# A change to a kernel

A Trainium2 kernel in raw Bass. Each change is traced through the code before it is run; then its result is given, and at the end why.

## The inputs

From the reference program:

~~~python
D_MODEL = 1024
BATCH = 1
SEQ = 256
DEPTH = 2
CHUNK = 64
HEAD_DIM = 64
N_Q_HEADS = 8
N_KV_HEADS = 2
ATTN_WIDTH = N_Q_HEADS * HEAD_DIM
KV_WIDTH = N_KV_HEADS * HEAD_DIM
WINDOW = 128
WINDOW_CHUNKS = WINDOW // CHUNK
ROPE_DIM = HEAD_DIM // 4
ROPE_THETA = 500000.0
CONV_WIDTH = D_MODEL // 2
CONV_KERNEL = 31
SSM_WIDTH = D_MODEL // 2
SSM_GROUP = 16
SSM_GROUPS = SSM_WIDTH // SSM_GROUP
SSM_STATE = 64
N_BRANCH = 3
D_FF = -(-8 * D_MODEL // (3 * 256)) * 256
EPS = 1e-6
DT_MIN = 1e-3
DT_MAX = 1e-1
NEG_INF = -1e30
OFF_K = ATTN_WIDTH
OFF_V = OFF_K + KV_WIDTH
OFF_CA = OFF_V + KV_WIDTH
OFF_CB = OFF_CA + CONV_WIDTH
OFF_SU = OFF_CB + CONV_WIDTH
OFF_G = OFF_SU + SSM_WIDTH
IN_WIDTH = OFF_G + N_BRANCH * D_MODEL
kernel_name = "hybrid_swa_conformer_s5_adaln_trunk"
~~~

The reference program's inputs, by name, type and shape:

~~~text
x: float32 [1, 256, 1024]
c: float32 [1, 1024]
positions: int32 [1, 256]
w_mod: float32 [2, 1024, 6144]
b_mod: float32 [2, 6144]
norm1_g: float32 [2, 1024]
w_in: float32 [2, 1024, 5376]
attn_sinks: float32 [2, 8]
w_attn_o: float32 [2, 512, 1024]
conv_dw_w: float32 [2, 31, 512]
conv_dw_b: float32 [2, 512]
conv_ln_g: float32 [2, 512]
conv_ln_b: float32 [2, 512]
conv_pw_w: float32 [2, 512, 1024]
ssm_a_re: float32 [2, 32, 64]
ssm_a_im: float32 [2, 32, 64]
ssm_log_dt: float32 [2, 32]
ssm_b_re: float32 [2, 32, 64, 16]
ssm_b_im: float32 [2, 32, 64, 16]
ssm_c_re: float32 [2, 32, 16, 64]
ssm_c_im: float32 [2, 32, 16, 64]
ssm_d: float32 [2, 512]
ssm_glu_a: float32 [2, 512, 1024]
ssm_glu_b: float32 [2, 512, 1024]
w_out: float32 [2, 1024, 1024]
norm2_g: float32 [2, 1024]
w_ffn_in: float32 [2, 1024, 5632]
w_ffn_out: float32 [2, 2816, 1024]
final_norm_g: float32 [1024]
~~~

## The kernel

This version passes the check below. Parts that the changes do not touch are left out, as marked.

~~~python
from contextlib import ExitStack
import numpy as np
import concourse.bass as bass
from concourse import mybir
ALU = mybir.AluOpType
ACT = mybir.ActivationFunctionType
F32 = mybir.dt.float32
F32R = mybir.dt.float32r
I32 = mybir.dt.int32
AX_X = mybir.AxisListType.X
P = 128
D = 1024
T = 256
DEPTH = 2
DK = D // P
# ... lines 16 to 18 left out
CHUNK = 64
# ... lines 20 to 23 left out
CT = CW // P
ST = 16
# ... lines 26 to 30 left out
ROPE_DIM = 16
# ... lines 32 to 41 left out
R_BMOD, R_N1, R_N2, R_DWB, R_LNG, R_LNB, R_D, R_ARE, R_AIM, R_FIN, R_C = 0, 48, 56, 64, 68, 72, 76, 80, 96, 112, 120
M_SH1, M_SC1, M_G1, M_SH2, M_SC2, M_G2 = 0, 8, 16, 24, 32, 40
def block_names():
# ... lines 45 to 49 left out
    for n in range(FK // 2):
        names += [("fg", n), ("fu", n)]
        if n:
            names += [("fo", n - 1)]
    return names + [("fo", FK // 2 - 1)]
# ... lines 55 to 66 stand in the diff
CONV_NORM_AT = 17
MOD_AT = {5 + n: (1, n) for n in range(DK)} | {14 + n: (2, n) for n in range(DK)}
NEXT_MOD_AT = {AT[("fg", 1)] + 3 * n: (0, n) for n in range(DK)}
# ... lines 70 to 75 stand in the diff
def lo_engine(i):
    return "pool" if NAMES[i][0] not in ("wo", "fg", "fu", "fo") else "dve"
# ... lines 78 to 90 left out
    count, slot_of, landed, after = [0] * N_RAW, {}, {}, {}
# ... lines 92 to 105 left out
UNIT_OF = [(l, i, n) for l in range(DEPTH) for i in range(NB) if NAMES[i][0] != "fo" for n in range(N_UNITS.get(NAMES[i][0], 1))]
# ... lines 107 to 109 left out
        self.sem, self.n = sem, 0
# ... lines 111 to 114 left out
def trunk(nc, A, out):
    with ExitStack() as ctx:
        def sb(name, shape, dt=F32):
            return ctx.enter_context(nc.sbuf_tensor(name, shape, dt))
        def sem(name):
            return ctx.enter_context(nc.semaphore(name))
        bank = [ctx.enter_context(nc.psum_tensor(f"bank{n}", [P, 512], F32)) for n in range(8)]
        b_mod, b_y = bank[2], bank[3]
        b_bu = [bank[4], bank[5]]
        b_s, b_t = bank[6], bank[7]
# ... lines 125 to 129 left out
        hhi = sb("hhi", [P, DK, T], F32R)
        hlo = sb("hlo", [P, DK, T], F32R)
# ... lines 132 to 137 left out
        prod = [sb(f"prod{n}", [P, 4, T]) for n in range(2)]
        u_ssm = sb("u_ssm", [P, CT, T])
# ... lines 140 to 143 left out
        kT = sb("kT", [P, T])
        vv = sb("vv", [P, 3, P])
        rtmp = m[:, 0:2, :]
        pr = h[:, 4:6, :].rearrange("p a b -> p (a b)").rearrange("p (t k) -> p t k", t=4)
# ... lines 148 to 154 stand in the diff
        iota = sb("iota", [P, T])
        ident = sb("ident", [P, P])
        ones = sb("ones", [P, P])
        rot = sb("rot", [P, P])
        consts = sb("consts", [P, 16])
# ... lines 160 to 163 left out
        vec = [sb(f"vec{l}", [P, P]) for l in range(DEPTH)]
# ... lines 165 to 167 left out
        modv = sb("modv", [P, 48])
        scale1 = sb("scale1", [P, DK])
        scale2 = sb("scale2", [P, DK])
# ... lines 171 to 176 left out
        bt = uc_flat[:, 0:512].rearrange("p (a s i) -> p a s i", a=2, i=GROUP)
        bsrc = uc_flat[:, 512:1024].rearrange("p (s i) -> p s i", i=2 * GROUP)
# ... lines 179 to 184 stand in the diff
        esink = sb("esink", [P, 4])
        rden = sb("rden", [P, 4])
        posi = modrow[:, 0:T].bitcast(I32)
        s_const, s_const2, s_bc, s_x = sem("const_landed"), sem("late_const_landed"), sem("bc_landed"), sem("x_landed")
        s_rows = [sem(f"rows_landed{l}") for l in range(DEPTH)]
        s_land = [sem(f"raw_landed{n}") for n in range(N_RAW)]
        s_hi, s_unit, s_modused = sem("hi_ready"), sem("unit_ready"), sem("mod_weights_used")
        s_lo = {"pool": sem("lo_ready_pool"), "dve": sem("lo_ready_dve")}
        s_dve, s_act = sem("dve_step"), sem("act_step")
        s_out = sem("out_stored")
        ldt_spread, vec_tr, vec_cp, x_tr, x_cp, silu_c, c_ready = (
            sem(n) for n in "ldt_spread vec_tr vec_cp x_tr x_cp silu_c c_ready".split())
        mod_row, mod_tr, mod_ready = (
# ... lines 198 to 207 stand in the diff
            sem(n) for n in "sigb_ready uc_ready conv_ready csum_ready mean_ready cent_ready csq_ready cvar_ready cstd_ready cnorm_ready csilu_ready c_hi c_lo".split())
        gate_ready, ao_read, cp_read, glsig_ready, gl_read, gl_done = (
            sem(n) for n in "gate_ready ao_read cp_read glsig_ready gl_read gl_done".split())
        x_mid, x_next, silu_ready, act_ready, act_hi, act_lo, ffn_sum = (
            sem(n) for n in "x_mid x_next silu_ready act_ready act_hi act_lo ffn_sum".split())
        prep_exp, prep_ang, prep_mag, prep_arg, prep_sin, bc_src, bc_tr, bc_cp = (
            sem(n) for n in "prep_exp prep_ang prep_mag prep_arg prep_sin bc_src bc_tr bc_cp".split())
        rope_ang, rope_sin, rope_tab, tab_ang, tab_sin, tab_ready = (
            sem(n) for n in "rope_ang rope_sin rope_tab tab_ang tab_sin tab_ready".split())
        fin_ready, fin_tr, fin_cp = (
            sem(n) for n in "fin_ready fin_tr fin_cp".split())
# ... lines 219 to 223 left out
        def _(sp):
            sp.dma_start(ident[:, :], A["c_ident"]).then_inc(s_const, 16)
            sp.dma_start(consts[:, :], A["c_small"]).then_inc(s_const, 16)
# ... lines 227 to 298 left out
        def _(pe):
            mm = nc.tensor.matmul
            def hi_lo(o, w_hi, w_lo, a_hi, a_lo, start, stop):
                mm(o, w_hi, a_hi, start=start, stop=False, skip_group_check=True)
                mm(o, w_hi, a_lo, start=False, stop=False, skip_group_check=True)
                return mm(o, w_lo, a_hi, start=False, stop=stop, skip_group_check=True)
            def unit_bank(l, i, n=0):
                b = l * BANKS + BANK0[i] + n
                if b >= 2:
                    pl, pi, pn = UNIT_OF[b - 2]
# ... lines 309 to 315 stand in the diff
                        "glb": (glsig_ready, 4 * pl + 2 * kn + pn + 1), "gla": (gl_read, 4 * pl + 2 * kn + pn + 1),
                        "wo": (x_mid, 4 * pl + kn + 1), "fg": (silu_ready, NF * pl + kn + 1), "fu": (act_ready, NF * pl + kn + 1),
                    }[kind]
                    pe.wait_ge(done, value)
                return bank[b % 2]
            def mod_block(l, ng, k):
# ... lines 322 to 325 left out
                elif k == 0:
                    pe.wait_ge(mod_ready, MOD_NO[item] // DK)
# ... lines 328 to 336 left out
            def mean_square(n):
                if n == 0:
                    pe.wait_ge(s_const2, 16 * 5)
                elif n % 2:
                    pe.wait_ge(y_used, n + 1)
# ... lines 342 to 375 stand in the diff
                    o = (b_s, b_t, b_s)[c]
                    if c == 2:
                        pe.wait_ge(rope_ready, 3 * l + 1)
                    for j in range(2 if c < 2 else 1):
# ... lines 380 to 385 stand in the diff
                p = slice(g * HEAD, (g + 1) * HEAD)
                if r == 0:
                    pe.wait_ge(rope_ready, 3 * l + 3)
                else:
                    pe.wait_ge(ex_ready, n)
                for t in range(4):
# ... lines 392 to 394 left out
                    else:
                        for c in range(2):
                            last = mm(o[c * CHUNK:(c + 1) * CHUNK, :], qT[p, t, P + c * CHUNK:P + (c + 1) * CHUNK],
                                      kT[p, CHUNK * (c + 1):CHUNK * (c + 1) + KEYS], start=(t == 0), stop=(t == 3), skip_group_check=True)
                last.then_inc(sc_ready, 1)
            def probs_t(l, r):
# ... lines 401 to 407 stand in the diff
                    last = nc.tensor.transpose(b_t[:, t * P:(t + 1) * P], pr[:, t, :], ident[:, :])
                last.then_inc(pt_ready, 1)
            def attend(l, r):
                n = 4 * l + r
# ... lines 412 to 419 stand in the diff
                else:
                    for c in range(2):
                        last = mm(o[:, :, c * CHUNK:(c + 1) * CHUNK], vv[:, 1 + c, p], pT[:, :, c * CHUNK:(c + 1) * CHUNK],
# ... lines 423 to 432 left out
            def bc_transposes(l, n):
                pe.wait_ge(bc_src, 4 * l + n + 1)
# ... lines 435 to 441 stand in the diff
                last.then_inc(bc_tr, 1)
            def main_block(l, i, mid):
                kind, n = NAMES[i]
                mi = l * NB + i
                W, V = whi[mi % N_HI], wlo[mi % N_LO]
                pe.wait_ge(s_lo[lo_engine(i)], LO_NO[(l, i)] + 1)
# ... lines 448 to 466 stand in the diff
                        pe.wait_ge({"ao": at_lo, "cp": c_lo, "glb": ys_lo}[kind], {"ao": 4 * (l + 1), "cp": l + 1, "glb": l + 1}[kind])
                    for half in range(2):
                        o = unit_bank(l, i, half)
# ... lines 470 to 473 left out
                        last.then_inc(s_unit, 1)
# ... lines 475 to 492 left out
                else:
# ... lines 494 to 500 left out
                    last.then_inc(s_unit, 1)
            pe.wait_ge(s_const, 32)
            for l in range(DEPTH):
# ... lines 504 to 512 left out
                if l == 0:
                    pe.wait_ge(s_x, 32)
                    for k in range(DK):
                        for j in range(2):
                            last = nc.tensor.transpose(bank[4 + k // 2][:, (k % 2) * T + j * P:(k % 2) * T + (j + 1) * P],
                                                       h[:, 4 * j + k // 2, (k % 2) * P:(k % 2 + 1) * P], ident[:, :])
                        if k % 2:
# ... lines 520 to 530 stand in the diff
                        mod_columns(n)
# ... lines 532 to 535 left out
                    if i - 1 in ATTN_AT:
# ... lines 537 to 560 stand in the diff
        @block.gpsimd
        def _(pool):
            for l in range(DEPTH):
                for i in range(NB):
# ... lines 565 to 568 left out
                    if mi >= N_LO:
                        pool.wait_ge(s_unit, used(mi - N_LO))
                    nc.gpsimd.tensor_tensor(wlo[mi % N_LO][:, :], raw[SLOT[("main", l, i)]][:, :], whi[mi % N_HI][:, :].bitcast(F32),
                                            ALU.subtract).then_inc(s_lo["pool"], 1)
        @block.scalar
        def _(act):
            step = Steps(s_act)
            fn = nc.scalar.activation
            def halves(ap):
                return ap.rearrange("p (c t) -> p c t", c=2)
            def hi(mi):
# ... lines 580 to 583 left out
                if mi >= N_HI:
                    act.wait_ge(s_unit, used(mi - N_HI))
                fn(whi[mi % N_HI][:, :], raw[SLOT[item]][:, :], ACT.Copy).then_inc(s_hi, 1)
            def unit(l, i, n=0):
# ... lines 588 to 608 stand in the diff
                    act.wait_ge(mod_tr, n)
                fn(modrow[:, :], b_mod[:, :], ACT.Copy).then_inc(mod_row, 1)
            def prep(l):
                fn(small[:, 0, :], ldv[l][:, :], ACT.Exp).then_inc(prep_exp, 1)
                act.wait_ge(prep_ang, l + 1)
                fn(small[:, 3, :], small[:, 2, :], ACT.Exp).then_inc(prep_mag, 1)
                act.wait_ge(prep_arg, l + 1)
                fn(small[:, 6, :], small[:, 5, :], ACT.Sin)
                fn(small[:, 7, :], small[:, 5, :], ACT.Sin, scale=0.5).then_inc(prep_sin, 1)
            def bc_copy(l, n):
                act.wait_ge(bc_tr, 4 * l + n + 1)
                src = b_y[:, :].rearrange("p (c s) -> p c s", c=CT)
                if n < 2:
                    fn(bl[:, n], src, ACT.Copy).then_inc(bc_cp, 1)
                elif n == 2:
                    fn(cl[:, 0], src, ACT.Copy)
                    fn(cl[:, 1], src, ACT.Copy, scale=-1.0).then_inc(bc_cp, 1)
                else:
                    fn(cl[:, 2], src, ACT.Copy, scale=-1.0).then_inc(bc_cp, 1)
            def table(l, n):
                q = slice(4 * n, 4 * n + 4)
                act.wait_ge(tab_ang, 4 * l + n + 1)
                fn(stab[:, q, :], m[:, :, :], ACT.Sin, scale=2 * PI_LOW)
                fn(ctab[:, q, :], m[:, :, :], ACT.Sin, scale=PI_LOW).then_inc(tab_sin, 1)
# ... lines 633 to 653 left out
            def conv_silu(l):
                act.wait_ge(cvar_ready, l + 1)
                fn(mean[:, :], b_t[:, T:2 * T], ACT.Sqrt, bias=consts[:, 7:8], scale=1.0 / CW).then_inc(cstd_ready, 1)
# ... lines 657 to 661 left out
                act.wait_ge(s_unit, used(l * NB + AT[("ao", 1)]))
                fn(bhi[:, :, :], yc[:, :, :], ACT.Copy).then_inc(c_hi, 1)
            def ssm_hi(l):
                act.wait_ge(y_used, 2 * (l + 1))
                act.wait_ge(s_unit, used(l * NB + AT[("cp", 1)]))
                fn(bhi[:, :, :], ys[:, :, :], ACT.Copy).then_inc(ys_hi, 1)
            def post(l, i):
                kind, n = NAMES[i]
                two = slice(2 * n, 2 * n + 2)
                if kind == "su":
                    fn(u_ssm[:, two, :], halves(unit(l, i)), ACT.Copy).then_inc(u_ready, 1)
# ... lines 673 to 679 stand in the diff
                    fn(tmp[:, :, :], halves(unit(l, i)), ACT.Sigmoid).then_inc(sigb_ready, 1)
                elif kind in ("ga", "gc", "gs"):
                    b = unit(l, i)
                    if kind != "ga":
                        act.wait_ge(ao_read if kind == "gc" else cp_read, 4 * l + n + 1)
                    fn(gate[:, two, :], halves(b), ACT.Sigmoid).then_inc(gate_ready, 1)
                elif kind == "glb":
                    for half in range(2):
                        b = unit(l, i, half)
                        if n:
                            act.wait_ge(gl_read, 4 * l + half + 1)
                        fn(prod[half][:, 0:2, :], halves(b), ACT.Sigmoid).then_inc(glsig_ready, 1)
                elif kind == "fg":
# ... lines 693 to 696 left out
                    fn(gate[:, a:a + 2, :], halves(b), ACT.Silu).then_inc(silu_ready, 1)
                elif kind == "fu":
                    act.wait_ge(act_ready, l * NF + n + 1)
                    if n >= 2:
                        act.wait_ge(s_unit, used(l * NB + AT[("fo", n - 2)]))
                    a = 2 * (n % 2)
                    fn(bhi[:, a:a + 2, :], gate[:, a:a + 2, :], ACT.Copy).then_inc(act_hi, 1)
            act.wait_ge(vec_cp, 1)
            fn(cact[:, :], vec[0][:, R_C:R_C + DK], ACT.Silu).then_inc(silu_c, 1)
            for n in range(4):
                act.wait_ge(x_tr, n + 1)
                fn(x[:, 2 * n:2 * n + 2, :], halves(bank[4 + n][:, :]), ACT.Copy).then_inc(x_cp, 1)
# ... lines 709 to 712 left out
                bc_copy(0, n)
# ... lines 714 to 725 stand in the diff
                    for n in mod_ends_at(l, i):
# ... lines 727 to 733 left out
                    if i == CONV_NORM_AT:
# ... lines 735 to 741 stand in the diff
                            prep(l + 1)
                        if i - 1 in BC_AT:
# ... lines 744 to 758 stand in the diff
                    act.wait_ge(stat_ready, 2 * DEPTH + 1)
                fn(h[:, 2 * n:2 * n + 2, :], halves(bank[4 + n][:, :]), ACT.Copy).then_inc(fin_cp, 1)
        @block.vector
        def _(dve):
            step = Steps(s_dve)
            V = nc.vector
            def then(ins):
                dve.wait_ge(s_dve, step(ins))
            def bcast(ap, n):
                return ap.rearrange("p (a o) -> p a o", o=1).to_broadcast([ap.shape[0], ap.shape[1], n])
            def rows4(ap, n):
                return ap.rearrange("p (o t) -> p o t", o=1).to_broadcast([P, n, T])
# ... lines 771 to 780 left out
            def unit(l, i, n=0):
                dve.wait_ge(s_unit, l * UNITS + UNIT0[i] + n + 1)
                return bank[(l * BANKS + BANK0[i] + n) % 2][:, :]
# ... lines 784 to 845 left out
            def table(l, n):
                k = prod[0][:, :, :]
                if l or n:
                    dve.wait_ge(tab_sin, 4 * l + n)
                then(V.tensor_tensor(m[:, :, :], rows4(iota[:, :], 4), bcast(small[:, 9, 4 * n:4 * n + 4], T), ALU.mult))
                then(V.tensor_scalar(k, m[:, :, :], ROUND, None, ALU.add))
                then(V.tensor_scalar(k, k, ROUND, None, ALU.subtract))
                V.tensor_tensor(m[:, :, :], m[:, :, :], k, ALU.subtract).then_inc(tab_ang, 1)
            def table_cos(l, n):
                q = slice(4 * n, 4 * n + 4)
                dve.wait_ge(tab_sin, 4 * l + n + 1)
                then(V.tensor_tensor(ctab[:, q, :], ctab[:, q, :], ctab[:, q, :], ALU.mult))
                then(V.tensor_scalar(ctab[:, q, :], ctab[:, q, :], -2.0, 1.0, ALU.mult, ALU.add))
            def mod_vectors(l, ng):
# ... lines 860 to 862 left out
                V.tensor_tensor(modv[:, c0:c0 + 16].rearrange("p (q j) -> p j q", q=4), b_mod[:, 0:16].rearrange("p (j q) -> p j q", q=4),
                                vec[l][:, c0:c0 + 16].rearrange("p (q j) -> p j q", q=4), ALU.add).then_inc(mod_ready, 1)
                dve.wait_ge(mod_ready, n + 1)
# ... lines 866 to 886 stand in the diff
                    w = 2 if c < 2 else 1
                    src = halves((b_s, b_t, b_s)[c][:, :])[:, 0:w, :]
                    q = qT[:, 2 * c:2 * c + 2, :] if c < 2 else kT[:, :].rearrange("p (o t) -> p o t", o=1)
                    step(V.tensor_tensor(rtmp[:, 0:w, :], src, rows4(sinr[:, :], w), ALU.mult))
# ... lines 891 to 896 stand in the diff
                sk = sink[:, l, 4 * g:4 * g + 4]
# ... lines 898 to 916 left out
            def ssm(l, t):
                n = l * ST + t
                cs, sn = rows4(ctab[:, t, :], 2), rows4(stab[:, t, :], 2)
                r = small[:, 3, t:t + 1].to_broadcast([P, T])
                pd = prod[t % 2]
                dve.wait_ge(bu_ready, n + 1)
                bu = halves(b_bu[t % 2][:, :])
                step(V.tensor_tensor(m[:, 0:2, :], bu, cs, ALU.mult))
                V.tensor_tensor(m[:, 2:4, :], bu, sn, ALU.mult).then_inc(bu_used, 1)
                dve.wait_ge(bu_used, n + 1)
                step(V.tensor_tensor(m[:, 0, :], m[:, 0, :], m[:, 3, :], ALU.add))
                step(V.tensor_tensor(m[:, 1, :], m[:, 1, :], m[:, 2, :], ALU.subtract))
                dve.wait_ge(s_dve, step.n - 1)
                step(V.tensor_tensor_scan(m[:, 0, :], r, m[:, 0, :], 0.0, ALU.mult, ALU.add))
                dve.wait_ge(s_dve, step.n - 1)
                then(V.tensor_tensor_scan(m[:, 1, :], r, m[:, 1, :], 0.0, ALU.mult, ALU.add))
                if n >= 2:
                    dve.wait_ge(y_ready, n - 1)
                V.tensor_tensor(pd[:, 0:2, :], m[:, 0:2, :], cs, ALU.mult)
                V.tensor_tensor(pd[:, 2:4, :], m[:, 0:2, :], sn, ALU.mult).then_inc(prod_ready, 1)
                dve.wait_ge(prod_ready, n + 1)
            def ssm_y(l, half):
                n = 2 * l + half
                dve.wait_ge(y_ready, 8 * (n + 1))
                for c in range(2):
                    k = 2 * half + c
                    last = V.scalar_tensor_tensor(out=ys[:, k, :], in0=u_ssm[:, k, :], scalar=vec[l][:, R_D + k:R_D + k + 1],
                                                  in1=b_y[:, c * T:(c + 1) * T], op0=ALU.mult, op1=ALU.add)
                last.then_inc(y_used, 1)
            def conv(l, pair, seg):
                for k in range(8 * seg, min(8 * seg + 8, TAPS)):
                    for c in (2 * pair, 2 * pair + 1):
# ... lines 949 to 951 left out
                        else:
                            dve.wait_ge(s_dve, step.n - 1)
# ... lines 954 to 958 left out
            def conv_center(l):
                dve.wait_ge(mean_ready, l + 1)
                V.tensor_tensor(yc[:, :, :], yc[:, :, :], rows4(mean[:, :], 4), ALU.subtract).then_inc(cent_ready, 1)
            def conv_norm(l):
                dve.wait_ge(cstd_ready, l + 1)
                then(V.reciprocal(mean[:, :], mean[:, :]))
                V.tensor_tensor(yc[:, :, :], yc[:, :, :], rows4(mean[:, :], 4), ALU.mult).then_inc(cnorm_ready, 1)
                dve.wait_ge(c_hi, l + 1)
                V.tensor_tensor(blo[:, :, :], yc[:, :, :], bhi[:, :, :].bitcast(F32), ALU.subtract).then_inc(c_lo, 1)
            def ssm_lo(l):
                dve.wait_ge(ys_hi, l + 1)
# ... lines 970 to 978 stand in the diff
                    dve.wait_ge(uc_ready, 2 * l + n + 1)
                elif kind in ("ao", "cp", "gla"):
                    for half in range(2):
# ... lines 982 to 985 left out
                        if half == 0 and n == 0:
                            dve.wait_ge(gate_ready, 12 * l + {"ao": 4, "cp": 8, "gla": 12}[kind])
                        if kind == "ao":
                            V.tensor_tensor(h[:, q, :], b, gate[:, q, :], ALU.mult).then_inc(ao_read, 1)
                        elif kind == "cp":
                            V.tensor_tensor(tmp[:, :, :], b, gate[:, q, :], ALU.mult).then_inc(cp_read, 1)
                            dve.wait_ge(cp_read, v)
                            then(V.tensor_tensor(h[:, q, :], h[:, q, :], tmp[:, :, :], ALU.add))
                        else:
                            dve.wait_ge(glsig_ready, v)
# ... lines 996 to 1007 stand in the diff
                        k = 2 * n + c
                        last = V.scalar_tensor_tensor(out=x[:, k, :], in0=b[:, c * T:(c + 1) * T], scalar=modv[:, M_G1 + k:M_G1 + k + 1],
                                                      in1=x[:, k, :], op0=ALU.mult, op1=ALU.add)
                    last.then_inc(x_mid, 1)
                elif kind == "fu":
# ... lines 1013 to 1018 left out
                    V.tensor_tensor(blo[:, a, :], gate[:, a, :], bhi[:, a, :].bitcast(F32), ALU.subtract).then_inc(act_lo, 1)
                elif kind == "fo" and n == NF - 1:
                    for k in range(DK):
                        if k % 2 == 0:
                            if k < DK - 2:
                                dve.wait_ge(ffn_sum, 3 * l + k // 2 + 1)
                            else:
                                dve.wait_ge(s_unit, used(l * NB + i))
                        last = V.scalar_tensor_tensor(out=x[:, k, :], in0=bank[4 + k // 2][:, (k % 2) * T:(k % 2 + 1) * T],
                                                      scalar=modv[:, M_G2 + k:M_G2 + k + 1], in1=x[:, k, :], op0=ALU.mult, op1=ALU.add)
                        if k % 2:
                            last.then_inc(x_next, 1)
# ... lines 1031 to 1044 left out
            then(V.tensor_copy(tmp[:, 1, :], posi))
            then(V.tensor_scalar(tmp[:, 1, :], tmp[:, 1, :], consts[:, 6:7], None, ALU.mult))
            reduce_angle(tmp[:, 0, :], tmp[:, 1, :], rtmp[:, 0, :]).then_inc(rope_ang, 1)
# ... lines 1048 to 1059 stand in the diff
                    for n in mod_ends_at(l, i - 1):
                        mod_vectors(*divmod(n, 3))
                    if i == AT[("cb", 0)]:
                        then(V.memset(uc[:, :, 0:PAD], 0.0))
                    if i == ROPE_AT:
# ... lines 1065 to 1077 stand in the diff
                        conv(l, *CONV_AT[i])
                    if i == CONV_NORM_AT:
# ... lines 1080 to 1086 stand in the diff
                            prep(l + 1)
                        if i in BC_AT:
                            bc_source(l + 1, BC_AT[i])
# ... lines 1090 to 1113 stand in the diff
def constants():
    p = np.arange(P)
# ... lines 1116 to 1119 left out
    half = ROPE_DIM // 2
# ... lines 1121 to 1141 left out
~~~

## The check

Each version is built for the chip and then run in the instruction-level simulator with its race detector on. The run must end, and the outputs must be finite and agree with the reference within bounds. A version can fail by a data race, a semaphore race, a deadlock, NaN or inf, wrong values, a read of memory that it has not written, or a refusal by the build. The simulator fills memory that was never written with NaN and refuses most reads of bytes that still belong to an earlier tile.

## Change 1, to the kernel above

~~~diff
--- before.py
+++ after.py
@@ -55,12 +55,16 @@
 NAMES = block_names()
 NB = len(NAMES)
 AT = {name: i for i, name in enumerate(NAMES)}
-N_UNITS = {"kv": 2, "ao": 2, "cp": 2, "gla": 2, "glb": 2}
+N_UNITS = {"ao": 2, "cp": 2, "gla": 2, "glb": 2}
 UNIT0 = [sum(N_UNITS.get(NAMES[j][0], 1) for j in range(i)) for i in range(NB + 1)]
 BANK0 = [sum(N_UNITS.get(NAMES[j][0], 1) for j in range(i) if NAMES[j][0] != "fo") for i in range(NB + 1)]
 UNITS, BANKS = UNIT0[NB], BANK0[NB]
 NF = FK // 2
-SSM_AT = {2: [0, 1], 3: [2, 3], 4: [4, 5], 5: [6, 7], 6: [8, 9], 7: [10], 8: [11], 17: [12], 18: [13], 19: [14], 20: [15]}
+SSM_PAIRS = [2, 4, 6, 8, 17, 19, 21, 23]
+SSM_IN_AT = {i: n for n, i in enumerate(SSM_PAIRS)}
+SSM_OUT_AT = {i + 2: n for n, i in enumerate(SSM_PAIRS)}
+SSM_AT = {i + c: 2 * n + c for n, i in enumerate(SSM_PAIRS) for c in range(2)}
+H_PER_LAYER, H0 = 2 * DK + 4, {"su": 0, "wo": DK, "fg": DK + 4}
 ROPE_AT = AT[("cb", 0)] + 1
 ATTN_AT = {7: 0, 8: 1, 9: 2, 10: 3}
 CONV_AT = {9 + n: (n // 4, n % 4) for n in range(8)}
@@ -70,6 +74,7 @@
 PREP_AT = AT[("fg", 1)]
 BC_AT = {PREP_AT + 1 + 2 * n: n for n in range(4)}
 TABLE_AT = {AT[("fg", 5 + n)]: n for n in range(4)}
+FIRST_TABLE_AT = {0: 2, 1: 3}
 N_LOADS = {"q": 4, "ao": 2}
 N_RAW, N_HI, N_LO = 4, 3, 2
 AHEAD = 2
@@ -148,7 +153,7 @@
         pT = h[:, 6:8, :].rearrange("p a b -> p (a b)").rearrange("p (t k) -> p t k", t=4)
         tmp = sb("tmp", [P, 2, T])
         rinv = sb("rinv", [P, T])
-        mean = rinv
+        vT = mean = rinv
         modrow = sb("modrow", [P, 512])
         cosr = sb("cosr", [P, T])
         sinr = sb("sinr", [P, T])
@@ -179,6 +184,7 @@
         csrc = prod[1][:, 2:4, :].rearrange("p a b -> p (a b)").rearrange("p (c n) -> p c n", c=CT)
         bl = sb("bl", [P, 2, CT, P])
         cl = sb("cl", [P, 3, CT, P])
+        rt = sb("rt", [P, 2])
         mx = sb("mx", [P, 4])
         nmx = sb("nmx", [P, 4])
         den = sb("den", [P, 4])
@@ -198,10 +204,11 @@
             sem(n) for n in "mod_row mod_tr mod_ready".split())
         sq_ready, stat_ready, rms_ready, h_ready, hhi_ready, hlo_ready = (
             sem(n) for n in "sq_ready stat_ready rms_ready h_ready hhi_ready hlo_ready".split())
+        diag_ready, rinv_ready = sem("diag_ready"), sem("rinv_ready")
         u_ready, bu_ready, bu_used, prod_ready, y_ready, y_used, ys_hi, ys_lo = (
             sem(n) for n in "u_ready bu_ready bu_used prod_ready y_ready y_used ys_hi ys_lo".split())
-        qk_ready, rot_ready, rope_ready, v_ready = (
-            sem(n) for n in "qk_ready rot_ready rope_ready v_ready".split())
+        qk_ready, rot_ready, rope_ready, vt_ready, v_ready = (
+            sem(n) for n in "qk_ready rot_ready rope_ready vt_ready v_ready".split())
         sc_ready, mx_ready, ex_ready, pr_ready, pt_ready, pt_copied, pv_ready, at_hi, at_lo = (
             sem(n) for n in "sc_ready mx_ready ex_ready pr_ready pt_ready pt_copied pv_ready at_hi at_lo".split())
         sigb_ready, uc_ready, conv_ready, csum_ready, mean_ready, cent_ready, csq_ready, cvar_ready, cstd_ready, cnorm_ready, csilu_ready, c_hi, c_lo = (
@@ -309,7 +316,7 @@
                     kind, kn = NAMES[pi]
                     done, value = {
                         "su": (u_ready, 2 * pl + kn + 1), "q": (qk_ready, 3 * pl + kn + 1),
-                        "kv": (qk_ready, 3 * pl + 3) if pn == 0 else (v_ready, pl + 1),
+                        "kv": (qk_ready, 3 * pl + 3),
                         "cb": (sigb_ready, 2 * pl + kn + 1), "ca": (uc_ready, 2 * pl + kn + 1),
                         "ga": (gate_ready, 12 * pl + kn + 1), "gc": (gate_ready, 12 * pl + 5 + kn), "gs": (gate_ready, 12 * pl + 9 + kn),
                         "ao": (ao_read, 4 * pl + 2 * kn + pn + 1), "cp": (cp_read, 4 * pl + 2 * kn + pn + 1),
@@ -342,34 +349,42 @@
                 elif n < 2 * DEPTH:
                     pe.wait_ge(bc_cp, 4 * (n // 2 + 1))
                 for k in range(DK):
-                    if k % 4 == 0:
-                        pe.wait_ge(sq_ready, 2 * n + k // 4 + 1)
-                    last = mm(b_y[:, 0:T], ones[:, :], h[:, k, :], start=(k == 0), stop=(k == DK - 1))
+                    if k % 2 == 0:
+                        pe.wait_ge(sq_ready, 4 * n + k // 2 + 1)
+                    for j in range(2):
+                        last = mm(b_y[:, j:j + 1], h[:, k, j * P:(j + 1) * P], ones[:, 0:1], start=(k == 0 and j == 0), stop=(k == DK - 1), skip_group_check=True)
                 last.then_inc(stat_ready, 1)
-            def ssm_in(l, t):
-                n = l * ST + t
-                pe.wait_ge(u_ready, 2 * l + t // 8 + 1)
-                if t == 0:
+            def spread(n):
+                pe.wait_ge(diag_ready, n + 1)
+                mm(b_y[:, T:2 * T], ones[:, :], rinv[:, :], start=True, stop=True, skip_group_check=True).then_inc(rinv_ready, 1)
+            def ssm_in(l, pair):
+                n = l * ST + 2 * pair
+                pe.wait_ge(u_ready, 2 * l + pair // 4 + 1)
+                if pair == 0:
                     pe.wait_ge(bc_cp, 4 * (l + 1))
-                if n >= 2:
-                    pe.wait_ge(bu_used, n - 1)
-                r = 32 * (t % 4)
+                if n:
+                    pe.wait_ge(bu_used, n)
                 for c in range(2):
-                    last = mm(b_bu[t % 2][:, c * T:(c + 1) * T], bl[r:r + 32, c, t // 4, :], u_ssm[r:r + 32, t // 4, :], start=True, stop=True)
-                last.then_inc(bu_ready, 1)
-            def ssm_out(l, t):
-                n = l * ST + t
-                pe.wait_ge(prod_ready, n + 1)
-                if t % 8 == 0 and n:
+                    for t in (2 * pair, 2 * pair + 1):
+                        r = 32 * (t % 4)
+                        last = mm(b_bu[t % 2][:, c * T:(c + 1) * T], bl[r:r + 32, c, t // 4, :], u_ssm[r:r + 32, t // 4, :], start=True, stop=True)
+                        if c == 1:
+                            last.then_inc(bu_ready, 1)
+            def ssm_out(l, pair):
+                n = l * ST + 2 * pair
+                pe.wait_ge(prod_ready, n + 2)
+                if n and pair % 4 == 0:
                     pe.wait_ge(y_used, n // 8)
-                if t == 0:
-                    pe.wait_ge(rms_ready, 2 * l + 1)
-                r = 32 * (t % 4)
-                half = (t // 4) % 2
+                if pair == 0:
+                    pe.wait_ge(h_ready, H_PER_LAYER * l + DK)
                 for c, w in enumerate((0, 2, 2, 1)):
-                    last = mm(b_y[r:r + 32, half * T:(half + 1) * T], cl[:, w, t // 4, r:r + 32], prod[t % 2][:, c, :],
-                              start=(c == 0), stop=(c == 3), skip_group_check=True)
-                last.then_inc(y_ready, 1)
+                    for t in (2 * pair, 2 * pair + 1):
+                        r = 32 * (t % 4)
+                        half = (t // 4) % 2
+                        last = mm(b_y[r:r + 32, half * T:(half + 1) * T], cl[:, w, t // 4, r:r + 32], prod[t % 2][:, c, :],
+                                  start=(c == 0), stop=(c == 3), skip_group_check=True)
+                        if c == 3:
+                            last.then_inc(y_ready, 1)
             def rotate(l):
                 pe.wait_ge(qk_ready, 3 * l + 3)
                 for c in range(3):
@@ -380,6 +395,10 @@
                         src = qT[:, 2 * c + j, :] if c < 2 else kT[:, :]
                         last = mm(o[:, j * T:(j + 1) * T], rot[:, :], src, start=(j == 0), stop=True, skip_group_check=True)
                     last.then_inc(rot_ready, 1)
+                pe.wait_ge(rope_ready, 3 * l + 2)
+                for c, t0 in enumerate((0, CHUNK, P)):
+                    last = nc.tensor.transpose(b_t[:, c * P:(c + 1) * P], vT[:, t0:t0 + P], ident[:, :])
+                last.then_inc(vt_ready, 1)
             def scores(l, r):
                 n = 4 * l + r
                 j, g = divmod(r, 2)
@@ -401,7 +420,7 @@
                 n = 4 * l + r
                 pe.wait_ge(pr_ready, n + 1)
                 if r == 0:
-                    pe.wait_ge(rope_ready, 3 * l + 2)
+                    pe.wait_ge(v_ready, l + 1)
                 else:
                     pe.wait_ge(at_lo, n)
                 for t in range(4):
@@ -412,8 +431,6 @@
                 j, g = divmod(r, 2)
                 p = slice(g * HEAD, (g + 1) * HEAD)
                 pe.wait_ge(pt_copied, n + 1)
-                if r == 0:
-                    pe.wait_ge(v_ready, l + 1)
                 o = b_t[p, :].rearrange("p (t q) -> p t q", t=4)
                 if j == 0:
                     last = mm(o, vv[:, 0, p], pT[:, :, :], start=True, stop=True)
@@ -435,7 +452,10 @@
                 if n:
                     pe.wait_ge(bc_cp, 4 * l + n)
                 else:
-                    pe.wait_ge(rms_ready, 2 * l if l else 1)
+                    if l:
+                        pe.wait_ge(h_ready, H_PER_LAYER * l)
+                    else:
+                        pe.wait_ge(rms_ready, 1)
                 for c in range(CT):
                     src = bsrc[:, 4 * c:4 * c + 4, :].rearrange("p a b -> p (a b)") if n < 2 else csrc[:, c, :]
                     last = nc.tensor.transpose(b_y[:, c * P:(c + 1) * P], src, ident[:, :])
@@ -448,19 +468,13 @@
                 w8 = [w[:, :].rearrange("p (k n) -> p k n", k=DK) for w in (W, V)]
                 w4 = [w[:, :].rearrange("p (k n) -> p k n", k=4) for w in (W, V)]
                 if n == 0 and kind in ("su", "wo", "fg"):
-                    pe.wait_ge(hlo_ready, 2 * (3 * l + {"su": 0, "wo": 1, "fg": 2}[kind]) + 2)
-                if kind == "kv":
                     o = unit_bank(l, i)
                     for k in range(DK):
-                        last = hi_lo(o[:, 0:T], w8[0][:, k, 0:P], w8[1][:, k, 0:P], hhi[:, k, :], hlo[:, k, :], k == 0, k == DK - 1)
-                    last.then_inc(s_unit, 1)
-                    mid()
-                    o = unit_bank(l, i, 1)
-                    for c in range(3):
-                        t0 = CHUNK * c if c < 2 else P
-                        for k in range(DK):
-                            last = hi_lo(o[:, c * P:(c + 1) * P], hhi[:, k, t0:t0 + P], hlo[:, k, t0:t0 + P],
-                                         w8[0][:, k, P:2 * P], w8[1][:, k, P:2 * P], k == 0, k == DK - 1)
+                        done = H_PER_LAYER * l + H0[kind] + (k // 2 if kind == "wo" else k) + 1
+                        pe.wait_ge(hlo_ready, done)
+                        for c in range(2):
+                            last = hi_lo(o[:, c * T:(c + 1) * T], w8[0][:, k, c * P:(c + 1) * P], w8[1][:, k, c * P:(c + 1) * P], hhi[:, k, :], hlo[:, k, :],
+                                         k == 0 and c == 0, k == DK - 1)
                     last.then_inc(s_unit, 1)
                 elif kind in ("ao", "cp", "gla", "glb"):
                     if n == 0 and kind != "gla":
@@ -520,11 +534,12 @@
                             last.then_inc(x_tr, 1)
             pe.wait_ge(vec_cp, DEPTH)
             mean_square(0)
-            for n in range(4):
-                bc_transposes(0, n)
             for k in range(DK):
                 mod_block(0, 0, k)
+                if k >= 4:
+                    bc_transposes(0, k - 4)
             mod_columns(0)
+            spread(0)
             for l in range(DEPTH):
                 for i in range(NB):
                     for n in mod_ends_at(l, i - 1):
@@ -537,24 +552,26 @@
                         probs_t(l, ATTN_AT[i - 1])
                     if i in ATTN_AT:
                         scores(l, ATTN_AT[i])
-                    for t in SSM_AT.get(i - 1, []):
-                        ssm_out(l, t)
-                    for t in SSM_AT.get(i, []):
-                        ssm_in(l, t)
+                    if i in SSM_OUT_AT:
+                        ssm_out(l, SSM_OUT_AT[i])
+                    if i in SSM_IN_AT:
+                        ssm_in(l, SSM_IN_AT[i])
                     if i in (CONV_NORM_AT, CONV_NORM_AT + 1):
                         conv_stat(l, i - CONV_NORM_AT)
                     if l + 1 < DEPTH and i - 1 in BC_AT:
                         bc_transposes(l + 1, BC_AT[i - 1])
                     if NAMES[i] == ("fg", 0):
                         mean_square(2 * l + 1)
+                        spread(2 * l + 1)
                     def mid():
                         if i - 1 in ATTN_AT:
                             attend(l, ATTN_AT[i - 1])
                     main_block(l, i, mid)
                 mean_square(2 * l + 2)
+                spread(2 * l + 2)
             for j in range(2):
                 for k in range(DK):
-                    pe.wait_ge(fin_ready, k // 4 + 1)
+                    pe.wait_ge(fin_ready, k + 1)
                     last = nc.tensor.transpose(bank[4 + 2 * j + k // 4][:, (k % 4) * P:(k % 4 + 1) * P], x[:, k, j * P:(j + 1) * P], ident[:, :])
                     if k % 4 == 3:
                         last.then_inc(fin_tr, 1)
@@ -588,21 +605,24 @@
                 act.wait_ge(s_unit, l * UNITS + UNIT0[i] + n + 1)
                 return bank[(l * BANKS + BANK0[i] + n) % 2][:, :]
             def norm(n):
-                for c in range(2):
+                for c in range(4):
                     if n == 0:
                         act.wait_ge(x_cp, 4)
                     elif n % 2:
-                        act.wait_ge(x_mid, 4 * (n // 2) + 4)
-                        act.wait_ge(hlo_ready, 2 * (3 * (n // 2) + 1) + 2)
+                        act.wait_ge(x_mid, 4 * (n // 2) + c + 1)
+                        act.wait_ge(hlo_ready, H_PER_LAYER * (n // 2) + H0["fg"])
                     else:
-                        act.wait_ge(x_next, 4 * (n // 2 - 1) + 2 * c + 2)
-                    fn(h[:, 4 * c:4 * c + 4, :], x[:, 4 * c:4 * c + 4, :], ACT.Square).then_inc(sq_ready, 1)
+                        act.wait_ge(x_next, 4 * (n // 2 - 1) + c + 1)
+                    fn(h[:, 2 * c:2 * c + 2, :], x[:, 2 * c:2 * c + 2, :], ACT.Square).then_inc(sq_ready, 1)
                 act.wait_ge(stat_ready, n + 1)
-                fn(rinv[:, :], b_y[:, 0:T], ACT.Sqrt, bias=consts[:, 7:8], scale=1.0 / D).then_inc(rms_ready, 1)
-            def h_hi(n):
-                for c in range(2):
-                    act.wait_ge(h_ready, 2 * n + c + 1)
-                    fn(hhi[:, 4 * c:4 * c + 4, :], h[:, 4 * c:4 * c + 4, :], ACT.Copy).then_inc(hhi_ready, 1)
+                fn(rt[:, :], b_y[:, 0:2], ACT.Sqrt, bias=consts[:, 7:8], scale=1.0 / D).then_inc(rms_ready, 1)
+            def norm_hi(l, kind, shift):
+                for k in range(DK):
+                    act.wait_ge(h_ready, H_PER_LAYER * l + H0[kind] + k + 1)
+                    fn(hhi[:, k, :], h[:, k, :], ACT.Identity, bias=modv[:, shift + k:shift + k + 1]).then_inc(hhi_ready, 1)
+            def mix_hi(l, c):
+                act.wait_ge(h_ready, H_PER_LAYER * l + H0["wo"] + c + 1)
+                fn(hhi[:, 2 * c:2 * c + 2, :], h[:, 2 * c:2 * c + 2, :], ACT.Copy).then_inc(hhi_ready, 1)
             def mod_copy(n):
                 act.wait_ge(s_modused, DK * (n + 1))
                 if n:
@@ -673,7 +693,9 @@
                 elif kind == "q":
                     fn(qT[:, two, :], halves(unit(l, i)), ACT.Copy).then_inc(qk_ready, 1)
                 elif kind == "kv":
-                    fn(kT[:, :], unit(l, i)[:, 0:T], ACT.Copy).then_inc(qk_ready, 1)
+                    b = unit(l, i)
+                    fn(kT[:, :], b[:, 0:T], ACT.Copy)
+                    fn(vT[:, :], b[:, T:2 * T], ACT.Copy).then_inc(qk_ready, 1)
                 elif kind == "cb":
                     if 2 * l + n:
                         act.wait_ge(uc_ready, 2 * l + n)
@@ -714,12 +736,12 @@
             act.wait_ge(rope_ang, 1)
             fn(sinr[:, :], tmp[:, 0, :], ACT.Sin)
             fn(cosr[:, :], tmp[:, 0, :], ACT.Sin, scale=0.5).then_inc(rope_sin, 1)
-            for n in range(4):
+            for n in range(2):
                 table(0, n)
             mod_copy(0)
             for mi in range(AHEAD):
                 hi(mi)
-            h_hi(0)
+            norm_hi(0, "su", M_SH1)
             for l in range(DEPTH):
                 for i in range(NB):
                     hi(l * NB + i + AHEAD)
@@ -735,7 +757,7 @@
                         conv_mean(l)
                     if i == CONV_NORM_AT + 1:
                         conv_silu(l)
-                    if i == AT[("gs", 3)]:
+                    if i == AT[("glb", 0)]:
                         ssm_hi(l)
                     if l + 1 < DEPTH:
                         if i == PREP_AT:
@@ -744,15 +766,18 @@
                             bc_copy(l + 1, BC_AT[i - 1])
                         if i in TABLE_AT:
                             table(l + 1, TABLE_AT[i])
+                    if l == 0 and i in FIRST_TABLE_AT:
+                        table(0, FIRST_TABLE_AT[i])
                     post(l, i)
-                    if NAMES[i] == ("gla", 1):
-                        h_hi(3 * l + 1)
+                    if NAMES[i][0] == "gla":
+                        for half in range(2):
+                            mix_hi(l, 2 * NAMES[i][1] + half)
                     if NAMES[i] == ("wo", 3):
                         norm(2 * l + 1)
-                        h_hi(3 * l + 2)
+                        norm_hi(l, "fg", M_SH2)
                 norm(2 * l + 2)
                 if l + 1 < DEPTH:
-                    h_hi(3 * l + 3)
+                    norm_hi(l + 1, "su", M_SH1)
             for n in range(4):
                 act.wait_ge(fin_tr, n + 1)
                 if n == 0:
@@ -866,21 +891,29 @@
                 if ng != 1:
                     s, m0, r0 = (scale1, M_SC1, R_N1) if ng == 0 else (scale2, M_SC2, R_N2)
                     then(V.scalar_tensor_tensor(out=s[:, :], in0=modv[:, m0:m0 + DK], scalar=1.0, in1=vec[l][:, r0:r0 + DK], op0=ALU.add, op1=ALU.mult))
-            def norm(n, s, shift):
+            def norm_root(n):
                 dve.wait_ge(rms_ready, n + 1)
-                then(V.reciprocal(rinv[:, :], rinv[:, :]))
-                for c in range(2):
-                    step(V.tensor_tensor(h[:, 4 * c:4 * c + 4, :], x[:, 4 * c:4 * c + 4, :], rows4(rinv[:, :], 4), ALU.mult))
-                for c in range(2):
-                    dve.wait_ge(s_dve, step.n - 1 + c)
-                    for k in range(4 * c, 4 * c + 4):
-                        last = V.tensor_scalar(h[:, k, :], h[:, k, :], s[:, k:k + 1], modv[:, shift + k:shift + k + 1], ALU.mult, ALU.add)
-                    last.then_inc(h_ready, 1)
-            def h_lo(n):
-                for c in range(2):
-                    dve.wait_ge(hhi_ready, 2 * n + c + 1)
-                    q = slice(4 * c, 4 * c + 4)
-                    V.tensor_tensor(hlo[:, q, :], h[:, q, :], hhi[:, q, :].bitcast(F32), ALU.subtract).then_inc(hlo_ready, 1)
+                then(V.reciprocal(rt[:, :], rt[:, :]))
+                for j in range(2):
+                    last = V.tensor_scalar(rinv[:, j * P:(j + 1) * P], ident[:, :], rt[:, j:j + 1], None, ALU.mult)
+                last.then_inc(diag_ready, 1)
+                dve.wait_ge(rinv_ready, n + 1)
+            def norm(l, kind, n, s, shift):
+                norm_root(n)
+                h0 = H_PER_LAYER * l + H0[kind]
+                for k in range(DK + 2):
+                    if k < DK:
+                        V.scalar_tensor_tensor(out=h[:, k, :], in0=x[:, k, :], scalar=s[:, k:k + 1], in1=b_y[:, T:2 * T],
+                                               op0=ALU.mult, op1=ALU.mult).then_inc(h_ready, 1)
+                    if k >= 2:
+                        j = k - 2
+                        dve.wait_ge(hhi_ready, h0 + j + 1)
+                        V.scalar_tensor_tensor(out=hlo[:, j, :], in0=h[:, j, :], scalar=modv[:, shift + j:shift + j + 1], in1=hhi[:, j, :].bitcast(F32),
+                                               op0=ALU.add, op1=ALU.subtract).then_inc(hlo_ready, 1)
+            def mix_lo(l, c):
+                dve.wait_ge(hhi_ready, H_PER_LAYER * l + H0["wo"] + c + 1)
+                q = slice(2 * c, 2 * c + 2)
+                V.tensor_tensor(hlo[:, q, :], h[:, q, :], hhi[:, q, :].bitcast(F32), ALU.subtract).then_inc(hlo_ready, 1)
             def rope(l):
                 for c in range(3):
                     dve.wait_ge(rot_ready, 3 * l + c + 1)
@@ -891,6 +924,8 @@
                     then(V.tensor_tensor(q, q, rows4(cosr[:, :], w), ALU.mult))
                     V.tensor_tensor(q, q, rtmp[:, 0:w, :], ALU.add).then_inc(rope_ready, 1)
                     dve.wait_ge(rope_ready, 3 * l + c + 1)
+                dve.wait_ge(vt_ready, l + 1)
+                V.tensor_copy(vv[:, :, :], b_t[:, 0:3 * P].rearrange("p (c d) -> p c d", c=3)).then_inc(v_ready, 1)
             def softmax_max(l, r):
                 n = 4 * l + r
                 j, g = divmod(r, 2)
@@ -970,9 +1005,7 @@
                 V.tensor_tensor(blo[:, :, :], ys[:, :, :], bhi[:, :, :].bitcast(F32), ALU.subtract).then_inc(ys_lo, 1)
             def post(l, i):
                 kind, n = NAMES[i]
-                if kind == "kv":
-                    V.tensor_copy(vv[:, :, :], unit(l, i, 1)[:, 0:3 * P].rearrange("p (c d) -> p c d", c=3)).then_inc(v_ready, 1)
-                elif kind == "ca":
+                if kind == "ca":
                     b = unit(l, i)
                     dve.wait_ge(sigb_ready, 2 * l + n + 1)
                     V.tensor_tensor(uc[:, 2 * n:2 * n + 2, PAD:PAD + T], halves(b), tmp[:, :, :], ALU.mult).then_inc(uc_ready, 1)
@@ -996,12 +1029,9 @@
                             V.tensor_tensor(tmp[:, :, :], b, prod[half][:, 0:2, :], ALU.mult).then_inc(gl_read, 1)
                             dve.wait_ge(gl_read, v)
                             then(V.tensor_tensor(tmp[:, :, :], tmp[:, :, :], gate[:, q, :], ALU.mult))
-                            last = V.tensor_tensor(h[:, q, :], h[:, q, :], tmp[:, :, :], ALU.add)
-                            if half:
-                                last.then_inc(h_ready, 1)
-                                dve.wait_ge(h_ready, 2 * (3 * l + 1) + n + 1)
-                            else:
-                                then(last)
+                            V.tensor_tensor(h[:, q, :], h[:, q, :], tmp[:, :, :], ALU.add).then_inc(h_ready, 1)
+                            dve.wait_ge(h_ready, H_PER_LAYER * l + H0["wo"] + 2 * n + half + 1)
+                            mix_lo(l, 2 * n + half)
                 elif kind == "wo":
                     b = unit(l, i)
                     for c in range(2):
@@ -1048,12 +1078,11 @@
             dve.wait_ge(rope_sin, 1)
             then(V.tensor_tensor(cosr[:, :], cosr[:, :], cosr[:, :], ALU.mult))
             then(V.tensor_scalar(cosr[:, :], cosr[:, :], -2.0, 1.0, ALU.mult, ALU.add))
-            for n in range(4):
+            for n in range(2):
                 table(0, n)
                 table_cos(0, n)
             mod_vectors(0, 0)
-            norm(0, scale1, M_SH1)
-            h_lo(0)
+            norm(0, "su", 0, scale1, M_SH1)
             for l in range(DEPTH):
                 for i in range(NB):
                     lo(l * NB + i + AHEAD)
@@ -1065,13 +1094,12 @@
                         rope(l)
                     if i in ATTN_AT:
                         softmax_max(l, ATTN_AT[i])
-                    for t in SSM_AT.get(i - 1, []):
-                        if t % 8 == 7:
-                            ssm_y(l, t // 8)
+                    if i in SSM_OUT_AT and SSM_OUT_AT[i] % 4 == 3:
+                        ssm_y(l, SSM_OUT_AT[i] // 4)
                     if i - 1 in ATTN_AT:
                         att_lo(l, ATTN_AT[i - 1])
-                    for t in SSM_AT.get(i, []):
-                        ssm(l, t)
+                    if i in SSM_AT:
+                        ssm(l, SSM_AT[i])
                     if i in ATTN_AT:
                         softmax_norm(l, ATTN_AT[i])
                     if i in CONV_AT:
@@ -1080,7 +1108,7 @@
                         conv_center(l)
                     if i == CONV_NORM_AT + 1:
                         conv_norm(l)
-                    if i == AT[("gs", 3)]:
+                    if i == AT[("glb", 0)]:
                         ssm_lo(l)
                     if l + 1 < DEPTH:
                         if i == PREP_AT:
@@ -1090,24 +1118,18 @@
                         if i in TABLE_AT:
                             table(l + 1, TABLE_AT[i])
                             table_cos(l + 1, TABLE_AT[i])
+                    if l == 0 and i in FIRST_TABLE_AT:
+                        table(0, FIRST_TABLE_AT[i])
+                        table_cos(0, FIRST_TABLE_AT[i])
                     post(l, i)
-                    if NAMES[i] == ("gla", 1):
-                        h_lo(3 * l + 1)
-                    if i + 1 < NB and NAMES[i] == ("wo", 3):
-                        norm(2 * l + 1, scale2, M_SH2)
-                        h_lo(3 * l + 2)
+                    if NAMES[i] == ("wo", 3):
+                        norm(l, "fg", 2 * l + 1, scale2, M_SH2)
                 if l + 1 < DEPTH:
-                    norm(2 * l + 2, scale1, M_SH1)
-                    h_lo(3 * l + 3)
-            dve.wait_ge(rms_ready, 2 * DEPTH + 1)
-            then(V.reciprocal(rinv[:, :], rinv[:, :]))
-            for c in range(2):
-                step(V.tensor_tensor(x[:, 4 * c:4 * c + 4, :], x[:, 4 * c:4 * c + 4, :], rows4(rinv[:, :], 4), ALU.mult))
-            for c in range(2):
-                dve.wait_ge(s_dve, step.n - 1 + c)
-                for k in range(4 * c, 4 * c + 4):
-                    last = V.tensor_scalar(x[:, k, :], x[:, k, :], vec[0][:, R_FIN + k:R_FIN + k + 1], None, ALU.mult)
-                last.then_inc(fin_ready, 1)
+                    norm(l + 1, "su", 2 * l + 2, scale1, M_SH1)
+            norm_root(2 * DEPTH)
+            for k in range(DK):
+                V.scalar_tensor_tensor(out=x[:, k, :], in0=x[:, k, :], scalar=vec[0][:, R_FIN + k:R_FIN + k + 1], in1=b_y[:, T:2 * T],
+                                       op0=ALU.mult, op1=ALU.mult).then_inc(fin_ready, 1)
 _INS = ("x", "c", "positions", "w_mod", "b_mod", "norm1_g", "w_in", "attn_sinks", "w_attn_o", "conv_dw_w", "conv_dw_b",
         "conv_ln_g", "conv_ln_b", "conv_pw_w", "ssm_a_re", "ssm_a_im", "ssm_log_dt", "ssm_b_re", "ssm_b_im", "ssm_c_re",
         "ssm_c_im", "ssm_d", "ssm_glu_a", "ssm_glu_b", "w_out", "norm2_g", "w_ffn_in", "w_ffn_out", "final_norm_g")
~~~

### Trace

1. Diff, in order.
- Tables: `kv` becomes one unit; SSM work runs in pairs; `H_PER_LAYER` = 20 with `H0` 0/8/12; `FIRST_TABLE_AT` = {0: 2, 1: 3}.
- Buffers: `vT` joins `mean`/`rinv`; `rt` [P,2]; semaphores `diag_ready`, `rinv_ready`, `vt_ready`.
- PE: `mean_square` into two columns of `b_y`; `spread`; paired `ssm_in`/`ssm_out`; V transposes in `rotate`; `v_ready` moved to `probs_t`; per-k waits in `main_block`; `bc_transposes` interleaved with `mod_block`.
- ACT: quartered squares, `norm_hi`, `mix_hi`, kv copies, `ssm_hi` at `("glb", 0)`.
- DVE: `norm_root`, `norm`, `mix_lo`, `vv` copy in `rope`, fused final norm.

2. Norm arithmetic. `mm(b_y[:, j:j + 1], h[:, k, j*P:(j+1)*P], ones[:, 0:1])` leaves the sum for token jP+m on partition m. At k=0, j=0 start clears the bank's bits. Column 1 then has start=False on a clear bit, so it overwrites (Trainium skill, PSUM page); later k adds. `rinv[:, jP+q] = ident[p,q]*rt[p,j]`, so ones.T @ rinv gives rt[q,j] on every partition. `b_y[:, T:2T]` therefore holds the reciprocal root per token, as intended.

3. Can `spread` overwrite live `b_y` data? For n=0, `bc_transposes(0,3)` fills the whole bank. `spread(0)` follows `mod_columns(0)`, and `diag_ready` comes from DVE after `mod_vectors(0,0)`. That needs `mod_row`, incremented by ACT's `mod_copy(0)`, behind its `bc_copy` calls; ScalarE's queue is strict FIFO. For odd n, `y_used >= n+1` precedes. For n=2, `bc_cp >= 8` precedes. For n=4, sq_ready depends on `x_next`, issued after norm 3's reads. ACT's read of columns 0:2 is ordered through rms_ready and diag_ready.

4. Later writers of `b_y`. `ssm_out` pair 0 waits `h_ready >= 20l+8`, the last fused product of that norm. `bc_transposes(1,0)` waits `h_ready >= 20`: 8+4+8, including the FFN norm. Both cover every DVE read of the broadcast.

5. Counts. Squares: 4 per norm; PE waits 4n+1 to 4n+4. su: hlo 20l+1..8; wo: 20l+9..12 by `k // 2`; fg: 20l+13..20. Odd ACT norm waits hlo_ready 20l+12, all four `mix_lo`, before h is squared. Final: `fin_ready` 1..8, one per k. No mismatch.

6. Split with shift. hhi rounds h+shift; hlo is `(h + shift) - hhi`. In DVE's loop at k=2, h[2] is issued, then j=0 waits `hhi_ready >= h0+1`; at k=9 only j=7 remains. ACT needs only h_ready of that j, issued earlier. No cycle. `modv` is rewritten by DVE only after it has waited for all eight hhi increments that follow ACT's reads.

7. New n==0 block: c=0,k=0 starts; c=1,k=0 has start=False in the same bank, whose bits are clear, so it overwrites. The k/c interleave is safe. s_unit rises once. kv takes the else arm, whose body is left out; ACT takes columns 0:T as K and T:2T as V.

8. V path. `vT[:, t0:t0+P]` with t0 = 0, 64, 128 ends at 256 and fills 384 columns of `b_t`, matching the removed offsets. The transposes wait rope_ready 3l+2, after DVE consumed `b_t` for c=1. DVE copies after `vt_ready`; `probs_t` r=0 waits `v_ready` before overwriting `b_t`, and the later `attend` is thereby covered. rope_ready 3l+2 needs only c=0,1, so there is no loop.

9. Is the three-way alias safe? Diagonal to vT: ACT has passed h_ready, after `rinv_ready`. vT to mean: DVE waits `vt_ready` before softmax work, on which ACT's later steps depend. Mean to diagonal: DVE's conv reads come before `norm_root` and are covered by `cnorm_ready`, which ACT awaits before raising the `c_hi` that DVE waits for, and ACT's mean write was awaited through `cstd_ready`.

10. SSM pairs. Inputs at i = 2,4,6,8,17,19,21,23; outputs two later; DVE t=0..7 at 2..9 and t=8..15 at 17..24. Layer 0, i=4: PE waits prod_ready 2 (DVE i=2,3), emits y_ready 2, then waits bu_used 2. DVE t=2 wants y_ready 1. Middle, i=19: PE waits prod_ready 10, then bu_used 10, both from DVE i=17,18. Last, i=25: prod_ready 16, y_ready 16, then ssm_y(0,1). No wait points to later work on its own queue.

11. Could row tiles meet in one bank? c=0 writes rows of t in `b_bu[0]` and of t+1 in `b_bu[1]`; c=1 repeats. The Trainium skill's PSUM page warns about different row tiles in one bank. The next pair uses other rows in these banks but waits `bu_used >= n`, meaning DVE read every earlier product. In `ssm_out` the interleaved groups lie in different 32-partition quadrants, so one start cannot clear the other's bits.

12. Do the late tables destroy `prod[0]`? `table(0,2)` and `table(0,3)` write `prod[0]` and `m`. The dictionary keys are i=0 and i=1; the first product is at i=2, behind `table_cos(0,3)`, which waits tab_sin 4. Tables 0,1 serve t=0..7, tables 2,3 serve t=8..15. Closed by `FIRST_TABLE_AT = {0: 2, 1: 3}`.

13. Mixer. `mix_hi` now begins at gla 0. DVE first waited gate_ready 12l+12, so every gate unit using hhi has been read. ACT waits one h_ready while DVE waits one hhi_ready; they alternate. At glb 0 DVE runs `ssm_y` before `ssm_lo`; ACT's `ssm_hi` waits y_used 2(l+1) and used(cp,1). The printed indices place the last output at 25; the exact place of glb 0 lies in left-out `block_names` lines, and a count of blocks (9 + 12 gates + 4) also gives 25.

14. Startup. bc transposes now follow mod blocks 4..7, in another bank from `b_mod`. The old order served them before any mod block, so their sources need no `s_modused`; ACT's bc copies precede `mod_copy(0)`. No cycle appears. The extra SBUF is 8 bytes per partition.

15. Operands: each fused DVE instruction has one PSUM input; the diagonal build is SBUF only; `ones[:, 0:1]` is a legal fp32 moving operand. The final in-place x update follows rms_ready, after ACT's squares.

16. Nothing found fails. The riskiest access is `spread` into a bank shared with SSM and B/C transposes, closed by `diag_ready` before it and `h_ready` after it. The remaining doubt is in left-out lines, mainly block order and the else arm. The forecast is a pass.

Verdict before the run: it passes the check (chance of passing: 84 in 100).

### Result

The version passed the check.

## Why change 1 passed

A near version deadlocked:

~~~text
DeadlockException: Deadlock detected!
simulate(): machine quiescent with 8 timeline(s) still parked — deadlock:
  Core 0: DVE waits for ACT, ACT waits for DVE.
  Core 0: DVE is stuck at I-10058 (TensorTensor, kernel.py:1005): ys_hi (Sem142) is 0 and must be >= 1. ACT I-8499 (Activation, kernel.py:687) would add 1, but comes 1 instruction after I-8498, where ACT is stuck; 1 more instruction would add to it.
  Core 0: ACT is stuck at I-8498 (EventSemaphore, just before kernel.py:687): y_used (Sem141) is 1 and must be >= 2. DVE I-10061 (TensorScalarPtr, kernel.py:978) would add 1, but comes 2 instructions after I-10058, where DVE is stuck; 2 more instructions would add to it.
[cut]
~~~

From that version to this one:

~~~diff
--- before.py
+++ after.py
@@ -758,5 +758,5 @@
                     if i == CONV_NORM_AT + 1:
                         conv_silu(l)
-                    if i == AT[("gs", 3)]:
+                    if i == AT[("glb", 0)]:
                         ssm_hi(l)
                     if l + 1 < DEPTH:
@@ -1109,5 +1109,5 @@
                     if i == CONV_NORM_AT + 1:
                         conv_norm(l)
-                    if i == AT[("gs", 3)]:
+                    if i == AT[("glb", 0)]:
                         ssm_lo(l)
                     if l + 1 < DEPTH:
~~~

The delicate place is the end of the paired SSM work. `SSM_PAIRS` ends at 23, so `SSM_OUT_AT` gives pair 7 the index 25. There DVE's second `ssm_y` of layer 0 waits for `y_ready` 16 and raises `y_used` to 2.

`ssm_hi` waits for `y_used` 2 before it raises `ys_hi`, and `ssm_lo` waits for that `ys_hi`. So on DVE, `ssm_y` has to come before `ssm_lo`. The line `if i == AT[("glb", 0)]:` ensures it, since within one block DVE reaches the `SSM_OUT_AT` test first. PE issues `ssm_out` before `main_block`, where the glb matmuls wait for `ys_lo`, and `prod_ready` 16 comes from DVE's block 24. The chain closes.

The near version used `AT[("gs", 3)]`. Its message shows DVE at I-10058 with `ys_hi` 0, ACT at I-8498 with `y_used` 1 where 2 is needed, and the missing increment at I-10061, behind DVE's own stop. The gs block therefore came before index 25. In the kernel before the change, `SSM_AT` ended at 20, so `ssm_y` ran at 21 and the gs placement was late enough. The rule comes from the code and the message: a queue cannot pass a wait whose increment lies further along a chain that starts behind it on that queue.

The trace in hindsight. The forecast was right. Steps 10 and 13 decided it: step 10 put the last output at i=25, and step 13 set `ssm_y` before `ssm_lo` at glb 0 and found the wait for `y_used` 2(l+1). One step is stated too broadly: step 15 gives each fused DVE instruction one PSUM input, but the one that writes `hlo` reads only `h`, `modv` and `hhi` and has none; the limit of one still holds. Step 13 placed glb 0 by a count, 9 + 12 + 4 = 25, with `block_names` partly left out. The near message shows that gs 3 comes before 25, and the pass shows that glb 0 is late enough. Step 7 left the kv else arm unread, and step 14 inferred from the old order that B/C sources need no mod blocks; the pass settles both for the simulator, while a chip was not run.

To carry over. When paired or delayed work moves a producer's last step to a later block, recompute that block index and check that each consumer which stalls the producer's own queue is placed after it. Within the shared block, check the order in which the tests are written.
